# A change to a kernel

A Trainium2 kernel in Tile. Each change is traced through the code before it is run; then its result is given, and at the end why.

## The inputs

From the reference program:

~~~python
D_MODEL = 4096
BATCH = 1
SEQ = 256
DEPTH = 1
D_MIX = D_MODEL
HEAD_DIM = 128
W_A = 3 * D_MIX // 8
W_B = 5 * D_MIX // 16
W_C = D_MIX - W_A - W_B
H_A = W_A // HEAD_DIM
H_B = W_B // HEAD_DIM
CONV_WIDTH = 31
CHUNK = 128
POOL_WINDOWS = (2, 4, 8, 16)
N_POOL_GROUPS = len(POOL_WINDOWS)
C_GROUP = W_C // N_POOL_GROUPS
EPS = 1e-6
COL_WIDTHS = (W_A, W_A, W_A, W_B, W_B, W_B, W_C, W_C)
P_IN = 3 * W_A + 3 * W_B + 2 * W_C
SPLITS = (W_A, 2 * W_A, 3 * W_A, 3 * W_A + W_B, 3 * W_A + 2 * W_B, 3 * W_A + 3 * W_B, 3 * W_A + 3 * W_B + W_C)
kernel_name = "hybrid_conv_gmlp_pool_parallel_heads"
_first_inputs = setup_inputs
_narrow_inputs = setup_inputs
_drawn_inputs = setup_inputs
def setup_inputs(seed: int = 0) -> dict:
    key = jax.random.key(seed)
    ks = jax.random.split(key, 20)
    f32 = jnp.float32
    nrm = lambda k, shape, scale: jax.random.normal(k, shape, f32) * scale
    return {
        "x": nrm(ks[0], (BATCH, SEQ, D_MODEL), 1.0),
        "norm_g": 1.0 + nrm(ks[1], (DEPTH, D_MODEL), 0.02),
        "w_in": nrm(ks[2], (DEPTH, D_MODEL, P_IN), D_MODEL ** -0.5),
        "conv_w": nrm(ks[3], (DEPTH, CONV_WIDTH, W_A), CONV_WIDTH ** -0.5),
        "conv_b": nrm(ks[4], (DEPTH, W_A), 0.02),
        "a_ln_g": 1.0 + nrm(ks[5], (DEPTH, W_A), 0.02),
        "a_ln_b": nrm(ks[6], (DEPTH, W_A), 0.02),
        "a_pw": nrm(ks[7], (DEPTH, W_A, W_A), W_A ** -0.5),
        "b_ln_g": 1.0 + nrm(ks[8], (DEPTH, W_B), 0.02),
        "b_ln_b": nrm(ks[9], (DEPTH, W_B), 0.02),
        "b_ws": nrm(ks[10], (DEPTH, H_B, CHUNK, CHUNK), CHUNK ** -0.5),
        "b_bias": 1.0 + nrm(ks[11], (DEPTH, H_B, CHUNK), 0.02),
        "c_w": nrm(ks[12], (DEPTH, N_POOL_GROUPS, C_GROUP, C_GROUP), C_GROUP ** -0.5),
        "c_scale": 1.0 + nrm(ks[13], (DEPTH, W_C), 0.1),
        "w_out": nrm(ks[14], (DEPTH, D_MIX, D_MODEL), D_MIX ** -0.5),
        "final_g": 1.0 + nrm(ks[15], (D_MODEL,), 0.02),
    }
def setup_inputs(seed=0):
    import zlib
    import numpy as np
    out = dict(_first_inputs(seed))
    spreads = {}
    factors = {'norm_g': 4.441,
     'conv_b': 33.108,
     'a_ln_g': 64.0,
     'a_ln_b': 64.0,
     'b_ln_g': 44.379,
     'b_ln_b': 40.729,
     'b_bias': 31.315,
     'final_g': 7.997,
     'c_scale': 4.339}
    for name, (base, spread) in spreads.items():
        noise = np.random.default_rng([zlib.crc32(name.encode()), seed]).standard_normal(out[name].shape)
        drawn = base * np.exp(spread * noise) if base else spread * noise
        out[name] = __import__('jax').numpy.asarray(drawn.astype(out[name].dtype))
    for name, factor in factors.items():
        out[name] = (out[name] * factor).astype(out[name].dtype)
    return out
def setup_inputs(seed=0):
    out = dict(_narrow_inputs(seed))
    wider = {'a_ln_g': 8.74,
     'a_ln_b': 9.02,
     'b_ln_g': 5.36,
     'b_ln_b': 5.35,
     'b_bias': 5.15,
     'c_scale': 5.21,
     'final_g': 3.18}
    for name, times in wider.items():
        mean = out[name].mean()
        out[name] = (mean + times * (out[name] - mean)).astype(out[name].dtype)
    return out
def setup_inputs(seed=0):
    import zlib
    import numpy as np
    out = dict(_drawn_inputs(seed))
    spreads = {}
    factors = {}
    for name, (base, spread) in spreads.items():
        noise = np.random.default_rng([zlib.crc32(name.encode()), seed]).standard_normal(out[name].shape)
        drawn = base * np.exp(spread * noise) if base else spread * noise
        out[name] = __import__('jax').numpy.asarray(drawn.astype(out[name].dtype))
    for name, factor in factors.items():
        out[name] = (out[name] * factor).astype(out[name].dtype)
    return out
~~~

## The kernel

This version passes the check below.

~~~python
from collections import deque
from contextlib import ExitStack
import numpy as np
import concourse.bass as bass
import concourse.tile as tile
from concourse import mybir
from concourse._compat import with_exitstack
F32 = mybir.dt.float32
F32R = mybir.dt.float32r
AF = mybir.ActivationFunctionType
ALU = mybir.AluOpType
PSUM = bass.MemoryType.PSUM
P = 128
D = 4096
S = 256
W_A, W_B, W_C = 1536, 1280, 1280
TA, TB, TC = W_A // P, W_B // P, W_C // P
KT = D // P
TAPS = 31
PAD = TAPS - 1
CPAD = 16
POOL_WINDOWS = (2, 4, 8, 16)
EPS = 1e-6
GELU_C = 0.044715
GELU_S = 1.5957691216057308
SUB = 1024
HELD = 5
TOKENS_AT = 28
WARM = 10
ISSUE_ORDER = mybir.DependencyInfo(mybir.DependencyClass.NoSync, mybir.DependencyReason.DATA)
OFF = np.cumsum([0, W_A, W_A, W_A, W_B, W_B, W_B, W_C, W_C])
FIRST = [(n, int(OFF[i]) + m * P, 4, m) for m in range(0, TA, 4) for n, i in (("a_val", 0), ("a_glu", 1))]
V_COL = int(OFF[4])
V_CHUNKS = [(0, 512), (512, 512), (1024, 256)]
REST = [
    ("b_u", int(OFF[3]), TB, 0),
    ("b_gate", int(OFF[5]), TB, 0),
    ("c_in", int(OFF[6]), TC, 0),
    ("c_gate", int(OFF[7]), TC, 0),
    ("a_gate", int(OFF[2]), TA, 0),
]
def tiles_of(sections):
    return [(name, first + i, col + i * P) for name, col, n, first in sections for i in range(n)]
def groups_of(sections):
    t = tiles_of(sections)
    return [t[i : i + 4] for i in range(0, len(t), 4)]
C_BLOCKS = {0: [0, 1, 2], 1: [0, 1, 2], 2: [0, 1, 2, 3, 4], 3: [2, 3, 4], 4: [2, 3, 4]}
C_PIECES = [[0, 1], [2], [3, 4]]
FIRST_X = [2, 4, 4, 4, 6, 6, 6]
FIRST_W = [[512, 512, 1024], [1024, 1024], [1024, 1024]]
C_GROUP = W_C // len(POOL_WINDOWS)
PAIRED = [5, 6, 7, 8, 9, 10, 11, 13]
ORDER = [0, 5, 1, 6, 2, 7, 8, 3, 9, 4, 10, 11, 12, 13, 14, 15]
LAST_ORDER = [0, 5, 1, 6, 2, 7, 8, 3, 9, 10, 4, 11, 13, 12, 14, 15]
PN = 0
PCW = PN + KT
PCB = PCW + TA * TAPS
PLG = PCB + TA
PLB = PLG + TA
PCS = PLB + TA
NPAR = PCS + TC
@with_exitstack
def trunk(ctx: ExitStack, tc: tile.TileContext, x, xt, params, w1, wv, w2, w_pw, w_c, w_o, wst, bbias, blg, blb, fg, out):
    nc = tc.nc
    const = ctx.enter_context(tc.tile_pool(name="const", bufs=1))
    acts = ctx.enter_context(tc.tile_pool(name="acts", bufs=1))
    ctx.enter_context(tc.tile_pool(name="edge", bufs=1, side="right")).tile([P, 96], F32, name="edge")
    ring = ctx.enter_context(tc.tile_pool(name="ring", bufs=1, side="right"))
    front_ctx = ExitStack()
    weights = {"raw": front_ctx.enter_context(tc.tile_pool(name="raws", bufs=1, side="right")), "bufs": 4, "more": None, "at": 0}
    gate = front_ctx.enter_context(tc.tile_pool(name="gate", bufs=1, side="right"))
    ps = ctx.enter_context(tc.tile_pool(name="ps", bufs=1, space=PSUM))
    turns = {"acc": deque((1, 2, 3, 4, 6, 8)), "aux": deque((5, 7))}
    def bank(i):
        return ps.tile([P, 512], F32, tag=f"q{i}", name=f"q{i}", bufs=1)
    def in_turn(kind):
        turns[kind].rotate(-1)
        return bank(turns[kind][-1])
    def raw_tile(name):
        return weights["raw"].tile([P, 2048], F32, tag="raw", name=name, bufs=weights["bufs"])
    def f32(ap):
        return ap.bitcast(F32)
    CREDIT = 1100
    urgent, slow = deque(), deque()
    credit, clock, asleep, last_split, last_load = [0], [0], {}, [], []
    def traced():
        return nc.cur_bb.bb.instructions
    def step(q, task):
        at = len(traced())
        try:
            n = next(task)
            if n < 0:
                asleep[task] = clock[0] - n
            else:
                credit[0] -= n
        except StopIteration:
            q.remove(task)
        if q is slow and last_split:
            for ins in traced()[at:]:
                if ins.engine == mybir.EngineType.DVE:
                    tc.add_manual_dep(ins, last_split[0].name, ISSUE_ORDER, reason="no sooner than its share")
    def run_one():
        for q in (urgent, slow):
            for task in q:
                if asleep.get(task, 0) <= clock[0]:
                    step(q, task)
                    return True
                if q is urgent:
                    break
        return False
    def run_beside():
        clock[0] += 1
        credit[0] = min(credit[0] + CREDIT, 2 * CREDIT)
        while credit[0] > 0 and run_one():
            pass
    def finish(task):
        while task in slow:
            step(slow, task)
    def finish_all():
        while urgent or slow:
            clock[0] += 1
            run_one()
    def ew(n, mode=1):
        return int(65 + n / 0.96 / mode)
    def ew3(n):
        return int(130 + n / 0.96)
    E = ew(S)
    WAIT = -3
    AHEAD = 2
    pending = deque()
    def use_next():
        hi, lo, use = pending.popleft()
        use(hi, lo)
    def feed(hi, lo, use):
        pending.append((hi, lo, use))
        if len(pending) > AHEAD:
            use_next()
    def drain():
        while pending:
            use_next()
    class Source:
        def __init__(self, ap, order=None):
            self.ap, self.at = ap, 0
            self.order = deque(order or [])
        def load(self, n, parts=None):
            t = raw_tile("w_raw")
            at = 0
            if self.order:
                self.at = self.order.popleft() * P * 2048
            for w in parts or [n]:
                src = self.ap[self.at : self.at + P * w].rearrange("(p n) -> p n", p=P)
                nc.sync.dma_start(out=t[:, at : at + w], in_=src)
                if last_load:
                    tc.add_manual_dep(traced()[-1], last_load[0].name, ISSUE_ORDER, reason="in the order of use")
                last_load[:] = traced()[-1:]
                self.at += P * w
                at += w
            return t
    def split(raw, parts=1):
        n = raw.shape[-1]
        weights["at"] += 1
        if weights["more"] and weights["at"] % HELD < HELD - 3:
            pool, bufs = weights["more"], HELD - 3
        else:
            pool, bufs = ring, 3
        hi, lo = [pool.tile([P, SUB], F32R, tag=t, name=f"w_{t}", bufs=bufs) for t in ("hi", "lo")]
        for i in range(parts):
            w = slice(i * n // parts, (i + 1) * n // parts)
            nc.scalar.copy(out=hi[:, w], in_=raw[:, w])
            nc.vector.tensor_tensor(out=lo[:, w], in0=raw[:, w], in1=f32(hi[:, w]), op=ALU.subtract)
        last_split[:] = traced()[-1:]
        return hi, lo
    def stream(source, n_k, width, use):
        nk = SUB // width
        per = 2 * nk
        for k0 in range(0, n_k, per):
            raw = source.load(per * width)
            for j in range(0, per, nk):
                hi, lo = split(raw[:, j * width : (j + nk) * width])
                feed(
                    hi.rearrange("p (k w) -> p k w", k=nk),
                    lo.rearrange("p (k w) -> p k w", k=nk),
                    lambda h, l, k=k0 + j: use(k, nk, h, l),
                )
                run_beside()
    par = const.tile([P, NPAR], F32, name="par")
    nc.scalar.dma_start(out=par[:, :KT], in_=params[:, :KT])
    src_w1, src_wv, src_w2 = Source(w1), Source(wv), Source(w2)
    ones = const.tile([P, P], F32, name="ones")
    nc.gpsimd.memset(ones, 1.0)
    ident = const.tile([P, P], F32, name="ident")
    nc.gpsimd.memset(ident, 0.0)
    nc.gpsimd.affine_select(
        out=ident, in_=ident, compare_op=ALU.not_equal, fill=1.0, base=0, pattern=[[-1, P]], channel_multiplier=1
    )
    recip = const.tile([P, CPAD], F32, name="recip")
    for t in range(CPAD):
        nc.gpsimd.memset(recip[:, t : t + 1], 1.0 / (t + 1))
    r_tok = const.tile([P, 2], F32, name="r_tok")
    bias = const.tile([P, TB], F32, name="bias")
    tmp_ctx = ExitStack()
    tmp = tmp_ctx.enter_context(tc.tile_pool(name="tmp", bufs=1))
    def small(name, shape, bufs=2):
        return tmp.tile(shape, F32, tag=name, name=name, bufs=bufs)
    def rsqrt(out_ap, a, n, tag):
        s = small(f"{tag}_s", [P, n], 1)
        nc.scalar.activation(out=s, in_=a, func=AF.Sqrt)
        y = small(f"{tag}_y", [P, n], 1)
        nc.vector.reciprocal(out=y, in_=s)
        nc.vector.tensor_tensor(out=s, in0=y, in1=y, op=ALU.mult)
        nc.vector.tensor_tensor(out=s, in0=s, in1=a, op=ALU.mult)
        nc.vector.tensor_scalar(out=s, in0=s, scalar1=-0.5, scalar2=1.5, op0=ALU.mult, op1=ALU.add)
        nc.vector.tensor_tensor(out=out_ap, in0=y, in1=s, op=ALU.mult)
    warm_ps = in_turn("aux")
    for _ in range(WARM):
        nc.tensor.matmul(warm_ps[:, :P], lhsT=ones, rhs=ones, start=True, stop=True)
    warm = const.tile([P, 1], F32, name="warm")
    nc.scalar.activation(out=warm, in_=ones[:, :1], func=AF.Sigmoid)
    def act_tile():
        return acts.tile([P, 2, 2, P], F32R, tag="act", name="act", bufs=KT)
    def by_token(ap):
        return ap.rearrange("p (c t) -> p c t", c=2)
    def to_act(src, scale=None):
        t = act_tile()
        src = by_token(src)
        if scale is None:
            nc.scalar.copy(out=t[:, :, 0], in_=src)
            nc.vector.tensor_tensor(out=t[:, :, 1], in0=src, in1=f32(t[:, :, 0]), op=ALU.subtract)
        else:
            nc.scalar.activation(out=t[:, :, 0], in_=src, func=AF.Copy, scale=scale)
            nc.vector.scalar_tensor_tensor(
                out=t[:, :, 1], in0=src, scalar=scale, in1=f32(t[:, :, 0]), op0=ALU.mult, op1=ALU.subtract
            )
        return t
    xhl = []
    def load_xt(k0, n):
        raw = raw_tile("x_raw")
        src = xt[k0 * P * S : (k0 + n) * P * S].rearrange("(p n) -> p n", p=P)
        nc.sync.dma_start(out=raw[:, : n * S], in_=src)
        for j in range(n):
            k = k0 + j
            xhl.append(to_act(raw[:, j * S : (j + 1) * S], par[:, PN + k : PN + k + 1]))
    def turned(rows, m):
        ps = in_turn("aux")
        for c in range(2):
            nc.tensor.transpose(ps[:, c * P : (c + 1) * P], rows[:, c, m * P : (m + 1) * P], ident)
        return ps[:, :S]
    def token_factors():
        ssq = small("ssq_x", [P, 2, 2], 1)
        for c in range(2):
            for h in range(2):
                raw = raw_tile("x_rows")
                nc.sync.dma_start(out=raw, in_=x[c * P : (c + 1) * P, h * 2048 : (h + 1) * 2048])
                nc.scalar.activation(out=raw, in_=raw, func=AF.Square, accum_out=ssq[:, c, h : h + 1])
                yield -2
        a = small("a_x", [P, 2], 1)
        nc.vector.tensor_tensor(out=a, in0=ssq[:, :, 0], in1=ssq[:, :, 1], op=ALU.add)
        nc.vector.tensor_scalar(out=a, in0=a, scalar1=1.0 / D, scalar2=EPS, op0=ALU.mult, op1=ALU.add)
        yield -1
        rsqrt(r_tok, a, 2, "rv")
        yield -1
    def rows_product(ps, c, hi, lo, act, i, w0, w, f, l):
        hi, lo = [a[:, i, w0 : w0 + w] if len(a.shape) == 3 else a[:, i] for a in (hi, lo)]
        nc.tensor.matmul(ps[:, :w], lhsT=act[:, c, 0], rhs=hi, start=f, stop=False)
        nc.tensor.matmul(ps[:, :w], lhsT=act[:, c, 0], rhs=lo, start=False, stop=False)
        nc.tensor.matmul(ps[:, :w], lhsT=act[:, c, 1], rhs=hi, start=False, stop=l)
    def project_rows(source, rhs, w, evacuate, done=None):
        acc = []
        n_k = len(rhs)
        def use(k0, nk, hi, lo):
            for c in range(2):
                if k0 == 0:
                    acc.append(in_turn("acc"))
                for i in range(nk):
                    k = k0 + i
                    rows_product(acc[c], c, hi, lo, rhs[k], i, 0, w, k == 0, k == n_k - 1)
            if k0 + nk == n_k:
                evacuate(acc)
            if done:
                done(k0 + nk)
        stream(source, n_k, w, use)
    mid_ctx = ExitStack()
    mid = mid_ctx.enter_context(tc.tile_pool(name="mid", bufs=1))
    c_a = mid.tile([P, TA, S], F32, name="c_a")
    u_b = mid.tile([P, 2, W_B], F32, name="u_b")
    v = mid.tile([P, 2, W_B], F32, tag="m2", name="v")
    ws_sb = gate.tile([P, W_B], F32, tag="m3", name="ws_sb")
    h_a = gate.tile([P, TA, PAD + S], F32, tag="m1", name="h_a")
    late, tasks = {}, {}
    nc.gpsimd.memset(h_a[:, :, :PAD], 0.0)
    def r_of(c):
        return r_tok[:, c : c + 1]
    def normed(out_ap, pss, o, w):
        for c in range(2):
            nc.scalar.activation(out=out_ap[:, c], in_=pss[c][:, o : o + w], func=AF.Copy, scale=r_of(c))
    def sigmoid_of(z, **kw):
        s = small("s", [P, 512], 5)[:, : z.shape[-1]]
        nc.scalar.activation(out=s, in_=z, func=AF.Sigmoid, **kw)
        return s
    def to_channels(rows, out_of, n):
        for m in range(0, n, 2):
            ps = in_turn("aux")
            for i in range(2):
                for c in range(2):
                    at = (2 * i + c) * P
                    nc.tensor.transpose(ps[:, at : at + P], rows[:, c, (m + i) * P : (m + i + 1) * P], ident)
            yield 0
            nc.scalar.copy(out=out_of(m), in_=ps.rearrange("p (m t) -> p m t", m=2))
            yield 0
    def post_val(pss, col, o, w):
        late["hv"] = small("hv", [P, 2, 512], 1)
        normed(late["hv"], pss, o, w)
        yield 0
    def post_glu(pss, col, o, w):
        hv = late["hv"]
        for c in range(2):
            s = sigmoid_of(pss[c][:, o : o + w], scale=r_of(c))
            yield 0
            nc.vector.tensor_tensor(out=hv[:, c], in0=hv[:, c], in1=s, op=ALU.mult)
            yield ew(w)
        yield -1
        first = col // P
        yield from to_channels(hv, lambda m: h_a[:, first + m : first + m + 2, PAD:], w // P)
        slow.append(conv_a(first))
    def gelu(z, n):
        q = small("s", [P, 512], 5)[:, :n]
        nc.scalar.activation(out=q, in_=z, func=AF.Square)
        yield 0
        nc.vector.tensor_scalar(out=q, in0=q, scalar1=GELU_C, scalar2=1.0, op0=ALU.mult, op1=ALU.add)
        nc.vector.tensor_tensor(out=q, in0=q, in1=z, op=ALU.mult)
        yield ew(n, 2) + ew(n)
        nc.scalar.activation(out=q, in_=q, func=AF.Sigmoid, scale=GELU_S)
        yield 0
        nc.vector.tensor_tensor(out=z, in0=z, in1=q, op=ALU.mult)
        yield ew(n)
    def post_u(pss, col, o, w):
        normed(u_b[:, :, col : col + w], pss, o, w)
        yield 0
        for c in range(2):
            yield from gelu(u_b[:, c, col : col + w], w)
    def post_v(pss, col, o, w):
        normed(v[:, :, col : col + w], pss, o, w)
        yield 0
        for c in range(2):
            yield from gelu(v[:, c, col : col + w], w)
        if col + w == W_B:
            slow.appendleft(norm_v())
    def silu(out_ap, ps, c):
        s = sigmoid_of(ps, scale=r_of(c))
        yield 0
        nc.vector.scalar_tensor_tensor(
            out=s if out_ap is None else out_ap, in0=ps, scalar=r_of(c), in1=s, op0=ALU.mult, op1=ALU.mult
        )
        yield ew3(ps.shape[-1])
        return s
    def post_b_gate(pss, col, o, w):
        for c in range(2):
            s = yield from silu(None, pss[c][:, o : o + w], c)
            z = u_b[:, c, col : col + w]
            nc.vector.tensor_tensor(out=z, in0=z, in1=s, op=ALU.mult)
            yield ew(w)
    def post_c_in(pss, col, o, w):
        if "c" not in late:
            finish(tasks["mix"])
            late["c"] = mid.tile([P, TC, CPAD + S], F32, tag="m2", name="c_in")
            late["c_gate"] = gate.tile([P, 2, W_C], F32, tag="m3", name="c_gate")
            nc.gpsimd.memset(late["c"][:, :, :CPAD], 0.0)
        rows = small("hv", [P, 2, 512], 1)
        normed(rows[:, :, :w], pss, o, w)
        yield -1
        first = col // P
        yield from to_channels(rows, lambda m: late["c"][:, first + m : first + m + 2, CPAD:], w // P)
        if col + w == W_C:
            tasks["pool"] = pool_c()
            slow.append(tasks["pool"])
    def post_c_gate(pss, col, o, w):
        for c in range(2):
            yield from silu(late["c_gate"][:, c, col : col + w], pss[c][:, o : o + w], c)
    def post_a_gate(pss, col, o, w):
        if "a_gate" not in late:
            late["a_gate"] = gate.tile([P, 2, W_A], F32, tag="m1", name="a_gate")
        for c in range(2):
            yield from silu(late["a_gate"][:, c, col : col + w], pss[c][:, o : o + w], c)
    POST = {
        "a_val": post_val,
        "a_glu": post_glu,
        "b_u": post_u,
        "b_v": post_v,
        "b_gate": post_b_gate,
        "c_in": post_c_in,
        "c_gate": post_c_gate,
        "a_gate": post_a_gate,
    }
    def sections_of(group):
        out = []
        for name, m, _ in group:
            if out and out[-1][0] == name:
                out[-1][2] += P
            else:
                out.append([name, m * P, P])
        return out
    def evacuate_in(chunk):
        def evacuate(pss):
            while len(urgent) > 3:
                clock[0] += 1
                run_one()
            o = 0
            for name, col, w in chunk:
                urgent.append(POST[name](pss, col, o, w))
                o += w
        return evacuate
    def conv_a(first):
        for m0 in (first, first + 2):
            for j in range(TAPS):
                for m in (m0, m0 + 1):
                    w = par[:, PCW + m * TAPS + j : PCW + m * TAPS + j + 1]
                    src = h_a[:, m, j : j + S]
                    if j == 0:
                        nc.vector.tensor_scalar(
                            out=c_a[:, m], in0=src, scalar1=w, scalar2=par[:, PCB + m : PCB + m + 1], op0=ALU.mult, op1=ALU.add
                        )
                    else:
                        nc.vector.scalar_tensor_tensor(
                            out=c_a[:, m], in0=src, scalar=w, in1=c_a[:, m], op0=ALU.mult, op1=ALU.add
                        )
                yield 2 * ew3(S)
        if first + 4 == TA:
            tasks["norm_a"] = norm_a()
            slow.append(tasks["norm_a"])
    def over_channels(acc):
        ps = in_turn("aux")
        nc.tensor.matmul(ps[:, :S], lhsT=ones, rhs=acc, start=True, stop=True)
        return ps[:, :S]
    def norm_a():
        acc = small("ln_acc", [P, S], 1)
        nc.vector.tensor_tensor(out=acc, in0=c_a[:, 0], in1=c_a[:, 1], op=ALU.add)
        yield E
        for m in range(2, TA):
            nc.vector.tensor_tensor(out=acc, in0=acc, in1=c_a[:, m], op=ALU.add)
            yield E
        yield WAIT
        ps = over_channels(acc)
        yield WAIT
        mu = small("ln_mu", [P, S], 1)
        nc.scalar.activation(out=mu, in_=ps, func=AF.Copy, scale=1.0 / W_A)
        yield E
        acc2 = small("ln_acc", [P, S], 1)
        for m in range(TA):
            nc.vector.tensor_tensor(out=c_a[:, m], in0=c_a[:, m], in1=mu, op=ALU.subtract)
            yield E
            s = acc2 if m == 0 else small("s", [P, 512], 5)[:, :S]
            nc.scalar.activation(out=s, in_=c_a[:, m], func=AF.Square)
            yield E
            if m:
                nc.vector.tensor_tensor(out=acc2, in0=acc2, in1=s, op=ALU.add)
        yield WAIT
        ps = over_channels(acc2)
        yield WAIT
        a = small("ln_mu", [P, S], 1)
        nc.scalar.activation(out=a, in_=ps, func=AF.Copy, scale=1.0 / W_A, bias=EPS)
        yield E
        rs = small("ln_rs", [P, S], 1)
        rsqrt(rs, a, S, "ra")
        yield 6 * E
        for m in range(TA):
            g, b = par[:, PLG + m : PLG + m + 1], par[:, PLB + m : PLB + m + 1]
            z = c_a[:, m]
            nc.vector.tensor_tensor(out=z, in0=z, in1=rs, op=ALU.mult)
            nc.vector.tensor_scalar(out=z, in0=z, scalar1=g, scalar2=b, op0=ALU.mult, op1=ALU.add)
            s = sigmoid_of(z)
            yield E + ew(S, 2)
            nc.vector.tensor_tensor(out=z, in0=z, in1=s, op=ALU.mult)
            yield E
    def norm_v():
        stats = small("bn", [P, 2, len(V_CHUNKS), nc.vector.BN_STATS_DIM], 1)
        mv = small("bn_mv", [P, 2, 2], 1)
        for c in range(2):
            for i, (c0, w) in enumerate(V_CHUNKS):
                nc.vector.bn_stats(out=stats[:, c, i], in_=v[:, c, c0 : c0 + w])
                yield ew(w)
            nc.vector.bn_aggr(out=mv[:, c], in_=stats[:, c])
            yield E // 4
        a = small("bn_a", [P, 2], 1)
        nc.vector.tensor_scalar(out=a, in0=mv[:, :, 1], scalar1=EPS, scalar2=None, op0=ALU.add)
        rs = small("bn_rs", [P, 2], 1)
        rsqrt(rs, a, 2, "rv")
        yield WAIT
        for c0, w in V_CHUNKS:
            gb = {}
            for name, src in (("g", blg), ("b", blb)):
                t = small("gb", [P, 512], 2)
                nc.sync.dma_start(out=t[:, :w], in_=src[c0 : c0 + w].partition_broadcast(P))
                gb[name] = t[:, :w]
            yield 0
            for c in range(2):
                z = v[:, c, c0 : c0 + w]
                nc.vector.scalar_tensor_tensor(out=z, in0=z, scalar=mv[:, c, 0:1], in1=gb["g"], op0=ALU.subtract, op1=ALU.mult)
                yield ew3(w)
                nc.vector.scalar_tensor_tensor(out=z, in0=z, scalar=rs[:, c : c + 1], in1=gb["b"], op0=ALU.mult, op1=ALU.add)
                yield ew3(w)
    def mix_b():
        for h in range(TB):
            at = slice(h * P, (h + 1) * P)
            ps = in_turn("aux")
            nc.tensor.matmul(ps[:, :S], lhsT=ws_sb[:, at], rhs=v[:, :, at], start=True, stop=True)
            yield -2
            z = u_b[:, :, at]
            nc.vector.scalar_tensor_tensor(
                out=z, in0=by_token(ps[:, :S]), scalar=bias[:, h : h + 1], in1=z, op0=ALU.add, op1=ALU.mult
            )
            yield ew3(S)
    def pool_c():
        c = late["c"]
        for m in range(TC):
            halves = [(0, P, (m * P) // C_GROUP)]
            if (m * P) // C_GROUP != (m * P + P - 1) // C_GROUP:
                halves = [(0, 64, (m * P) // C_GROUP), (64, P, (m * P + 64) // C_GROUP)]
            src = c[:, m]
            sums = [src]
            for lvl in range(max(g for _, _, g in halves) + 1):
                step = 1 << lvl
                s = small(f"win{lvl % 2}", [P, CPAD + S], 1)
                nc.vector.tensor_tensor(out=s[:, step:], in0=sums[-1][:, step:], in1=sums[-1][:, : CPAD + S - step], op=ALU.add)
                nc.gpsimd.memset(s[:, :step], 0.0)
                yield E
                sums.append(s)
                for p0, p1, g in halves:
                    if g == lvl:
                        w = POOL_WINDOWS[g]
                        fix = small("fix", [P, CPAD], 2)
                        nc.vector.tensor_tensor(
                            out=fix[p0:p1, : w - 1], in0=s[p0:p1, CPAD : CPAD + w - 1], in1=recip[p0:p1, : w - 1], op=ALU.mult
                        )
                        nc.vector.tensor_tensor(
                            out=c[p0:p1, m, CPAD : CPAD + w - 1],
                            in0=fix[p0:p1, : w - 1],
                            in1=c[p0:p1, m, CPAD : CPAD + w - 1],
                            op=ALU.subtract,
                        )
                        nc.vector.scalar_tensor_tensor(
                            out=c[p0:p1, m, CPAD + w - 1 :],
                            in0=s[p0:p1, CPAD + w - 1 :],
                            scalar=1.0 / w,
                            in1=c[p0:p1, m, CPAD + w - 1 :],
                            op0=ALU.mult,
                            op1=ALU.subtract,
                        )
                        yield E + 150
    load_xt(0, FIRST_X[0])
    first = groups_of(FIRST)
    def first_group():
        acc = [in_turn("acc") for _ in range(2)]
        def use(k0, nk, hi, lo):
            order = [(i, c) for i in range(nk) for c in range(2)]
            for i, c in order:
                rows_product(acc[c], c, hi, lo, xhl[k0 + i], i, 0, 512, k0 + i == 0, k0 + i == KT - 1)
            if k0 + nk == KT:
                evacuate_in(sections_of(first[0]))(acc)
        at = FIRST_X[0]
        pieces = deque(FIRST_X[1:])
        for k0 in range(0, KT, 4):
            raw = src_w1.load(2048, FIRST_W[k0 // 4] if k0 // 4 < len(FIRST_W) else None)
            if pieces:
                load_xt(at, pieces[0])
                at += pieces.popleft()
            for j in (0, 2):
                hi, lo = split(raw[:, j * 512 : (j + 2) * 512], parts=2 if k0 + j == 0 else 1)
                feed(
                    hi.rearrange("p (k w) -> p k w", k=2),
                    lo.rearrange("p (k w) -> p k w", k=2),
                    lambda h, l, k=k0 + j: use(k, 2, h, l),
                )
                run_beside()
            if k0 == TOKENS_AT:
                nc.sync.dma_start(out=par[:, KT:], in_=params[:, KT:])
                nc.sync.dma_start(out=bias, in_=bbias.rearrange("(h p) -> p h", p=P), allow_slow_non_contiguous=True)
                urgent.append(token_factors())
    first_group()
    for group in first[1:]:
        project_rows(src_w1, xhl, 512, evacuate_in(sections_of(group)))
    nc.sync.dma_start(out=ws_sb, in_=wst)
    ws3 = ws_sb.rearrange("q (h p) -> q h p", p=P)
    nc.gpsimd.affine_select(
        out=ws3, in_=ws3, compare_op=ALU.is_ge, fill=0.0, base=0, pattern=[[0, TB], [1, P]], channel_multiplier=-1
    )
    for c0, w in V_CHUNKS:
        project_rows(src_wv, xhl, w, evacuate_in([("b_v", c0, w)]))
    hl = {}
    def convert(k_done):
        while len(hl) < k_done:
            i = len(hl)
            if i < TC:
                if i == 0:
                    finish(tasks["pool"])
                hl[i] = to_act(late["c"][:, i, CPAD:])
            elif i < TC + TA:
                if i == TC:
                    finish(tasks["norm_a"])
                hl[i] = to_act(c_a[:, i - TC])
            else:
                hl[i] = to_act(turned(u_b, i - TA - TC))
            credit[0] -= E
    rest = groups_of(REST)
    for gi, group in enumerate(rest):
        if gi == 5:
            tasks["mix"] = mix_b()
            slow.append(tasks["mix"])
        project_rows(src_w2, xhl, 512, evacuate_in(sections_of(group)), convert if gi == len(rest) - 1 else None)
    drain()
    def finish_urgent():
        while urgent:
            clock[0] += 1
            run_one()
    finish_urgent()
    assert not slow
    mid_ctx.close()
    tmp_ctx.close()
    def back(**kw):
        return ctx.enter_context(tc.tile_pool(bufs=1, reuse_waits="tile", **kw))
    sums = back(name="sums")
    combos = [sums.tile([P, 3, 2, P], F32R, name=f"combo{i}") for i in range(len(PAIRED))]
    d_hl, h_hl = [[hl[i] for i in r] for r in (range(TC), range(TC, TC + TA))]
    y_hl = {i: hl[TA + TC + i] for i in range(TB)}
    def scratch(name):
        return sums.tile([P, 4, 512], F32, tag="sums", name=name, bufs=2)
    def convert_pair(rows, m, k, scale=lambda i: 1.0):
        ps = in_turn("aux")
        for at, (i, c) in enumerate(((0, 1), (0, 0), (1, 0), (1, 1))):
            nc.tensor.transpose(ps[:, at * P : (at + 1) * P], rows[:, c, (m + i) * P : (m + i + 1) * P], ident)
        yield 0
        full = scratch("a_full").rearrange("p b n -> p (b n)").rearrange("p (b t) -> p b t", t=P)
        for i in range(2):
            src = by_token(ps[:, i * S : (i + 1) * S])
            nc.scalar.activation(out=full[:, 3 * i : 3 * i + 2], in_=src, func=AF.Copy, scale=scale(m + i))
        yield 0
        nc.vector.tensor_tensor(out=full[:, 2:6:3], in0=full[:, :1].broadcast_to([P, 2, P]), in1=full[:, 1:5:3], op=ALU.subtract)
        nc.vector.tensor_tensor(out=full[:, 6], in0=full[:, 1], in1=full[:, 5], op=ALU.subtract)
        nc.vector.tensor_tensor(out=full[:, 7], in0=full[:, 3], in1=full[:, 6], op=ALU.subtract)
        y_hl[k], y_hl[k + 1] = act_tile(), act_tile()
        parts = ((y_hl[k], full[:, 1:3]), (y_hl[k + 1], full[:, 3:5]), (combos[PAIRED.index(k // 2)], full[:, 5:8]))
        for t, src in parts:
            nc.scalar.copy(out=t[:, :, 0], in_=src)
        yield E + 2 * ew(P)
        for t, src in parts:
            nc.vector.tensor_tensor(out=t[:, :, 1], in0=src, in1=f32(t[:, :, 0]), op=ALU.subtract)
        yield 2 * E + ew(3 * P)
    def convert_a(m0, m1):
        for m in range(m0, m1, 2):
            k = TB + TC + m
            if k // 2 in PAIRED:
                yield from convert_pair(late["a_gate"], m, k)
                continue
            for i in range(2):
                y_hl[k + i] = to_act(turned(late["a_gate"], m + i))
                yield E
    def convert_c(m0, m1):
        for m in range(m0 // 2 * 2, m1 // 2 * 2, 2):
            yield from convert_pair(late["c_gate"], m, TB + m, lambda i: par[:, PCS + i : PCS + i + 1])
    def load_c(half, g):
        at = half * P * 2176
        raw = raw_tile("w_raw")
        t = raw[:, : 3 * C_GROUP].rearrange("p (k n) -> p k n", k=3)
        own = w_c[at + g * P * 1408 : at + g * P * 1408 + P * 768].rearrange("(p m k n) -> p m k n", p=P, m=2, k=3)
        shared = w_c[at + P * 768 : at + P * 1408].rearrange("(p k n) -> p k n", p=P, k=5)
        for m in range(2):
            nc.sync.dma_start(out=t[:, :, g * 64 + m * P : g * 64 + (m + 1) * P], in_=own[:, m])
        nc.sync.dma_start(out=t[:, :, (1 - g) * 256 : (1 - g) * 256 + 64], in_=shared[:, 2 * g : 2 * g + 3, g * 64 : g * 64 + 64])
        return raw[:, : 3 * C_GROUP]
    def use_c(hi, lo, half, g):
        at = (2 * half + g) * C_GROUP
        for c in range(2):
            ps = in_turn("acc")
            for i in range(3):
                rows_product(ps, c, hi, lo, d_hl[5 * half + 2 * g + i], i, 0, C_GROUP, i == 0, i == 2)
            z = late["c_gate"][:, c, at : at + C_GROUP]
            nc.vector.tensor_tensor(out=z, in0=z, in1=ps[:, :C_GROUP], op=ALU.mult)
        credit[0] -= 2 * ew(C_GROUP)
        urgent.append(convert_c(5 * half + 2 * g, 5 * half + (2, 5)[g]))
    for half in range(2):
        for g in range(2):
            hi, lo = [t[:, : 3 * C_GROUP].rearrange("p (k n) -> p k n", k=3) for t in split(load_c(half, g))]
            feed(hi, lo, lambda h, l, half=half, g=g: use_c(h, l, half, g))
            run_beside()
    def evacuate_pw(c0):
        def evacuate(pss):
            for c in range(2):
                z = late["a_gate"][:, c, c0 : c0 + 512]
                nc.vector.tensor_tensor(out=z, in0=z, in1=pss[c], op=ALU.mult)
            credit[0] -= 2 * ew(512)
            urgent.append(convert_a(c0 // P, c0 // P + 4))
        return evacuate
    src_pw = Source(w_pw)
    weights["more"] = back(name="more")
    for c0 in range(0, W_A, 512):
        project_rows(src_pw, h_hl, 512, evacuate_pw(c0))
    outp = fin = xn = ssq = None
    def branches_done():
        nonlocal outp, fin, xn, ssq
        finish_all()
        assert len(y_hl) == KT
        front_ctx.close()
        weights.update(raw=back(name="raws2"), bufs=3)
        outp = back(name="outp")
        xn = outp.tile([P, 2, D], F32, name="xn")
        fin = back(name="fin")
        ssq = fin.tile([P, 2, 9], F32, name="ssq")
        nc.scalar.activation(out=ssq[:, 0, 8:9], in_=ones[:, :1], func=AF.Sqrt)
    LAST = D - 512
    fg_bc = {}
    def load_rows(c0):
        at = len(traced())
        fg_bc[c0] = outp.tile([P, 512], F32, tag="fg", name="fg_bc", bufs=2)
        nc.sync.dma_start(out=fg_bc[c0], in_=fg[c0 : c0 + 512].partition_broadcast(P))
        nc.sync.dma_start(out=xn[:, :, c0 : c0 + 512], in_=x[:, c0 : c0 + 512].rearrange("(c p) d -> p c d", p=P))
        for ins in traced()[at:]:
            if ins.engine == mybir.EngineType.SP:
                tc.add_manual_dep(ins, last_load[0].name, ISSUE_ORDER, reason="behind the weights")
    def add_rows(c, ps, c0, w, i):
        z = xn[:, c, c0 : c0 + w]
        nc.vector.tensor_tensor(out=z, in0=ps, in1=z, op=ALU.add)
        nc.scalar.activation(out=ps, in_=z, func=AF.Square, accum_out=ssq[:, c, i : i + 1])
        return z
    def rows_done(c, ps, c0):
        z = add_rows(c, ps, c0, 512, c0 // 512)
        nc.vector.tensor_tensor(out=z, in0=z, in1=fg_bc[c0], op=ALU.mult)
    def product(q, a, w, j, f, l):
        hi, lo = [t[:, j * 512 : (j + 1) * 512] for t in w]
        nc.tensor.matmul(q, lhsT=a[:, 0], rhs=hi, start=f, stop=False)
        nc.tensor.matmul(q, lhsT=a[:, 0], rhs=lo, start=False, stop=False)
        nc.tensor.matmul(q, lhsT=a[:, 1], rhs=hi, start=False, stop=l)
    PLAIN = [[2, 3], [4, 8]]
    def paired_columns(g, last=False):
        q, begun, left, held = {}, set(), {}, []
        for p in range(KT // 2):
            for i in (1, 5, 6, 7, 2, 3, 4) if p in PAIRED else (2, 4, 3, 8):
                left[i] = left.get(i, 0) + (1 if p in PAIRED else 2)
        order = LAST_ORDER if last else ORDER
        final_pair = [p for p in order if p in PAIRED][-1]
        holds = [(p, h) for p in order for h in range(2)][-HELD:] if last else []
        def into(i, a, w, j):
            if i not in q:
                q[i] = bank(i)
            left[i] -= 1
            product(q[i], a, w, j, i not in begun, left[i] == 0)
            begun.add(i)
        def plain(p, h, w):
            if (p, h) in holds:
                held.append((p, h, w))
            for c in range(1 if held else 2):
                for j in range(2):
                    into(PLAIN[c][h], y_hl[2 * p + j][:, c], w, j)
                if p == order[-1] and not held:
                    rows_done(c, q[PLAIN[c][h]], (g + h) * 512)
        def seven(p, products, w):
            i = PAIRED.index(p)
            k, l = y_hl[2 * p], y_hl[2 * p + 1]
            for j, n in enumerate(products):
                a = {1: k[:, 0], 2: l[:, 0], 3: combos[i][:, 2], 4: l[:, 1], 5: combos[i][:, 0], 6: combos[i][:, 1], 7: k[:, 1]}[n]
                into(n, a, w, j)
            if p == final_pair and products == (6, 4):
                between()
        def between():
            s = scratch("c_sums")
            v, y = s[:, 0], s[:, 1]
            x11, x12 = [xn[:, 0, (g + h) * 512 : (g + h + 1) * 512] for h in range(2)]
            x21, x22 = [xn[:, 1, (g + h) * 512 : (g + h + 1) * 512] for h in range(2)]
            nc.scalar.copy(out=v, in_=q[1])
            nc.vector.tensor_tensor(out=x11, in0=q[1], in1=x11, op=ALU.add)
            nc.vector.tensor_tensor(out=v, in0=q[6], in1=v, op=ALU.subtract)
            nc.vector.tensor_tensor(out=y, in0=q[5], in1=v, op=ALU.add)
            nc.vector.tensor_tensor(out=v, in0=q[7], in1=v, op=ALU.add)
            nc.vector.tensor_tensor(out=x22, in0=q[7], in1=x22, op=ALU.add)
            nc.vector.tensor_tensor(out=x21, in0=x21, in1=v, op=ALU.subtract)
            nc.vector.tensor_tensor(out=x12, in0=x12, in1=y, op=ALU.add)
            nc.vector.tensor_tensor(out=x22, in0=x22, in1=y, op=ALU.add)
        for n, p in enumerate(order):
            if g == 0 and n == 2:
                branches_done()
            if n == 4:
                load_rows(g * 512)
                load_rows((g + 1) * 512)
            raw = raw_tile("w_raw")
            for h in range(2):
                at = ((g + h) * 8 + p // 2) * P * 2048
                src = w_o[at : at + P * 2048].rearrange("(p n) -> p n", p=P)
                nc.sync.dma_start(out=raw[:, h * 1024 : (h + 1) * 1024], in_=src[:, (p % 2) * 1024 : (p % 2 + 1) * 1024])
                tc.add_manual_dep(traced()[-1], last_load[0].name, ISSUE_ORDER, reason="in the order of use")
                last_load[:] = traced()[-1:]
            if p not in PAIRED:
                for h in range(2):
                    feed(*split(raw[:, h * 1024 : (h + 1) * 1024]), lambda a, b, p=p, h=h: plain(p, h, (a, b)))
                    run_beside()
                continue
            w = raw.rearrange("p (b n) -> p b n", b=4)
            s = scratch("w_sums")
            w57 = s[:, :2]
            nc.vector.tensor_tensor(out=w57, in0=w[:, 0::3], in1=w[:, 2:3].broadcast_to([P, 2, 512]), op=ALU.add)
            feed(*split(raw[:, :1024]), lambda a, b, p=p: seven(p, (1, 2), (a, b)))
            run_beside()
            nc.vector.tensor_tensor(out=s[:, 2], in0=s[:, 0], in1=w[:, 3], op=ALU.add)
            nc.vector.tensor_tensor(out=s[:, 3], in0=s[:, 2], in1=w[:, 1], op=ALU.add)
            feed(*split(raw[:, 1536:]), lambda a, b, p=p: seven(p, (3,), (a, b)))
            run_beside()
            flat = s.rearrange("p b n -> p (b n)")
            feed(*split(flat[:, :1024]), lambda a, b, p=p: seven(p, (5, 7), (a, b)))
            feed(*split(flat[:, 1024:]), lambda a, b, p=p: seven(p, (6, 4), (a, b)))
        if not last:
            return
        drain()
        rows_done(0, q[2], D - 1024)
        mean = mean_so_far(0, 7)
        add_rows(0, q[3], LAST, 512, 7)
        finish_rows(0, mean, 7, [512, 1024, 512, 1024, 512, 512])
        for h in range(2):
            parts = [(p, w) for p, i, w in held if i == h]
            out_q = q[PLAIN[1][h]]
            for p, w in parts:
                for j in range(2):
                    product(out_q, y_hl[2 * p + j][:, 1], w, j, False, p == parts[-1][0] and j == 1)
            if h == 0:
                rows_done(1, out_q, D - 1024)
        mean = mean_so_far(1, 7)
        add_rows(1, out_q, LAST, 512, 7)
        finish_rows(1, mean, 7, [512, 1024, 1024, 1024, 512])
    def mean_so_far(c, n):
        a = fin.tile([P, 1], F32, tag="fin_a", name="fin_a", bufs=2)
        nc.vector.tensor_reduce(out=a, in_=ssq[:, c, :n], axis=mybir.AxisListType.X, op=ALU.add)
        nc.vector.tensor_scalar(out=a, in0=a, scalar1=1.0 / D, scalar2=EPS, op0=ALU.mult, op1=ALU.add)
        return a
    def finish_rows(c, mean, i, pieces):
        a, y, s = [fin.tile([P, 1], F32, tag=f"fin_{n}", name=f"fin_{n}", bufs=2) for n in "mys"]
        nc.vector.tensor_scalar(out=a, in0=ssq[:, c, i : i + 1], scalar1=1.0 / D, scalar2=mean, op0=ALU.mult, op1=ALU.add)
        nc.scalar.activation(out=s, in_=a, func=AF.Sqrt)
        nc.vector.reciprocal(out=y, in_=s)
        nc.vector.tensor_scalar(out=s, in0=y, scalar1=y, scalar2=a, op0=ALU.mult, op1=ALU.mult)
        nc.vector.tensor_scalar(out=s, in0=s, scalar1=-0.5, scalar2=1.5, op0=ALU.mult, op1=ALU.add)
        nc.vector.tensor_tensor(out=y, in0=y, in1=s, op=ALU.mult)
        at = 0
        for i, w in enumerate(pieces):
            z = xn[:, c, at : at + w]
            if c == 0 and i in (1, 3):
                nc.scalar.activation(out=z, in_=z, func=AF.Copy, scale=y)
            elif at < LAST:
                nc.vector.tensor_scalar_mul(z, z, y)
            else:
                nc.vector.scalar_tensor_tensor(out=z, in0=z, scalar=y, in1=fg_bc[LAST], op0=ALU.mult, op1=ALU.mult)
            nc.sync.dma_start(out=out[c * P : (c + 1) * P, at : at + w], in_=z)
            at += w
    for g in range(0, 8, 2):
        paired_columns(g, g == 6)
def _blocks(w, width, per):
    k = w.shape[0] // P
    return w.reshape(k // per, per, P, width).transpose(0, 2, 1, 3).reshape(-1)
def _stationary(w, groups):
    return [_blocks(np.concatenate([w[:, c : c + P] for _, _, c in g], axis=1), P * len(g), 2048 // (P * len(g))) for g in groups]
def _layout(inputs):
    a = {k: np.asarray(v) for k, v in inputs.items()}
    x = np.ascontiguousarray(a["x"][0])
    xt = x.T.reshape(KT, P, S)
    pieces, at = [], 0
    for n in FIRST_X:
        pieces.append(xt[at : at + n].transpose(1, 0, 2).reshape(-1))
        at += n
    def cols(v):
        return v.reshape(-1, P).T
    params = np.concatenate(
        [
            cols(a["norm_g"][0]),
            a["conv_w"][0].reshape(TAPS, TA, P).transpose(2, 1, 0).reshape(P, TA * TAPS),
            cols(a["conv_b"][0]),
            cols(a["a_ln_g"][0]),
            cols(a["a_ln_b"][0]),
            cols(a["c_scale"][0]),
        ],
        axis=1,
    )
    w_in, w_out, pw, cw = a["w_in"][0], a["w_out"][0], a["a_pw"][0], a["c_w"][0]
    cblocks = []
    for half in range(2):
        full = np.zeros((640, 640), cw.dtype)
        for g in range(2):
            full[g * 320 : (g + 1) * 320, g * 320 : (g + 1) * 320] = cw[2 * half + g]
        for piece in C_PIECES:
            b = [full[k * P : (k + 1) * P, m * P : (m + 1) * P] for m in piece for k in C_BLOCKS[m]]
            cblocks.append(np.concatenate(b, axis=1).reshape(-1))
    w1 = _stationary(w_in, groups_of(FIRST))
    w1_first = []
    for i, parts in enumerate(FIRST_W):
        block = w1[0][i * P * 2048 : (i + 1) * P * 2048].reshape(P, 2048)
        w1_first += [c.reshape(-1) for c in np.split(block, np.cumsum(parts)[:-1], axis=1)]
    w1_first.append(w1[0][len(FIRST_W) * P * 2048 :])
    order = np.concatenate([np.arange(W_A, D), np.arange(W_A)])
    w_o = w_out[order]
    return {
        "x": x,
        "xt": np.concatenate(pieces),
        "params": np.ascontiguousarray(params),
        "w1": np.concatenate(w1_first + w1[1:]),
        "wv": np.concatenate([_blocks(w_in[:, V_COL + c0 : V_COL + c0 + w], w, 2048 // w) for c0, w in V_CHUNKS]),
        "w2": np.concatenate(_stationary(w_in, groups_of(REST))),
        "w_pw": np.concatenate([_blocks(pw[:, g : g + 512], 512, 4) for g in range(0, W_A, 512)]),
        "w_c": np.concatenate(cblocks),
        "w_o": np.concatenate([_blocks(w_o[:, c : c + 512], 512, 4) for c in range(0, D, 512)]),
        "wst": np.ascontiguousarray(a["b_ws"][0].transpose(2, 0, 1).reshape(P, TB * P)),
        "bbias": np.ascontiguousarray(a["b_bias"][0].reshape(-1)),
        "blg": np.ascontiguousarray(a["b_ln_g"][0]),
        "blb": np.ascontiguousarray(a["b_ln_b"][0]),
        "fg": np.ascontiguousarray(a["final_g"]),
    }
def kernel(**inputs):
    import concourse.bacc as _bacc
    from concourse.bass_utils import run_bass_kernel_spmd as _run
    nc = _bacc.Bacc("TRN2", target_bir_lowering=False, num_devices=1)
    arrays, args = {}, []
    for name, a in _layout(inputs).items():
        arrays[f"in_{name}_dram"] = a
        args.append(nc.dram_tensor(f"in_{name}_dram", a.shape, mybir.dt.from_np(a.dtype), kind="ExternalInput").ap())
    args.append(nc.dram_tensor("out_0_dram", (S, D), F32, kind="ExternalOutput").ap())
    with tile.TileContext(nc) as tc:
        trunk(tc, *args)
    r = _run(nc, [arrays], core_ids=[0])
    return r.results[0]["out_0_dram"].reshape(1, S, D)
~~~

## The check

Each version is built for the chip and then run in the instruction-level simulator with its race detector on. The run must end, and the outputs must be finite and agree with the reference within bounds. A version can fail by a data race, a semaphore race, a deadlock, NaN or inf, wrong values, a read of memory that it has not written, or a refusal by the build. The simulator fills memory that was never written with NaN and refuses most reads of bytes that still belong to an earlier tile. Tile gives a tile its slot at its first write; tiles of one tag take their slots in the order in which the code first writes them, while other ready work may be reordered; a deadlock over slots is found when the kernel is built. The race detector takes semaphore waits and drains, with what follows from them, as order. Queue order serves between TensorE's matmuls and transposes, except in the row-tile case below; on another engine it does not order a compute instruction's write after an earlier compute instruction's read, whatever the distance. It also counts as data races, when nothing orders them, two engines on one PSUM bank and 32-partition quadrant, reads included; two matmuls from different row tiles of one tiling mode into one bank and quadrant; and two Pool instructions in which different Q7 cores both read or both write the same 16 partitions, the cores being counted from each operand's start partition. A wait on an engine's compute instruction covers its earlier compute instructions. Most reads of SBUF or PSUM bytes last written under another tensor's name are refused, padding included.

## Change 1, to the kernel above

~~~diff
--- before.py
+++ after.py
@@ -49,9 +49,9 @@
 FIRST_X = [2, 4, 4, 4, 6, 6, 6]
 FIRST_W = [[512, 512, 1024], [1024, 1024], [1024, 1024]]
 C_GROUP = W_C // len(POOL_WINDOWS)
-PAIRED = [5, 6, 7, 8, 9, 10, 11, 13]
-ORDER = [0, 5, 1, 6, 2, 7, 8, 3, 9, 4, 10, 11, 12, 13, 14, 15]
-LAST_ORDER = [0, 5, 1, 6, 2, 7, 8, 3, 9, 10, 4, 11, 13, 12, 14, 15]
+PAIRED = [5, 6, 7, 8, 9, 10, 11, 12, 13]
+ORDER = [0, 5, 1, 6, 7, 2, 8, 9, 3, 10, 11, 4, 12, 13, 14, 15]
+LAST_ORDER = [0, 5, 6, 1, 7, 8, 2, 9, 10, 3, 11, 12, 13, 4, 14, 15]
 PN = 0
 PCW = PN + KT
 PCB = PCW + TA * TAPS
@@ -709,19 +709,17 @@
     fg_bc = {}
     def load_rows(c0):
         at = len(traced())
-        fg_bc[c0] = outp.tile([P, 512], F32, tag="fg", name="fg_bc", bufs=2)
-        nc.sync.dma_start(out=fg_bc[c0], in_=fg[c0 : c0 + 512].partition_broadcast(P))
         nc.sync.dma_start(out=xn[:, :, c0 : c0 + 512], in_=x[:, c0 : c0 + 512].rearrange("(c p) d -> p c d", p=P))
         for ins in traced()[at:]:
             if ins.engine == mybir.EngineType.SP:
                 tc.add_manual_dep(ins, last_load[0].name, ISSUE_ORDER, reason="behind the weights")
-    def add_rows(c, ps, c0, w, i):
+    def add_rows(c, ps, c0, w, i, minus=False):
         z = xn[:, c, c0 : c0 + w]
-        nc.vector.tensor_tensor(out=z, in0=ps, in1=z, op=ALU.add)
+        nc.vector.tensor_tensor(out=z, in0=ps, in1=z, op=ALU.subtract if minus else ALU.add)
         nc.scalar.activation(out=ps, in_=z, func=AF.Square, accum_out=ssq[:, c, i : i + 1])
         return z
-    def rows_done(c, ps, c0):
-        z = add_rows(c, ps, c0, 512, c0 // 512)
+    def rows_done(c, ps, c0, minus=False):
+        z = add_rows(c, ps, c0, 512, c0 // 512, minus)
         nc.vector.tensor_tensor(out=z, in0=z, in1=fg_bc[c0], op=ALU.mult)
     def product(q, a, w, j, f, l):
         hi, lo = [t[:, j * 512 : (j + 1) * 512] for t in w]
@@ -729,8 +727,13 @@
         nc.tensor.matmul(q, lhsT=a[:, 0], rhs=lo, start=False, stop=False)
         nc.tensor.matmul(q, lhsT=a[:, 1], rhs=hi, start=False, stop=l)
     PLAIN = [[2, 3], [4, 8]]
+    seeded = {}
+    def seed(i, c, c0):
+        seeded[i] = bank(i)
+        nc.scalar.copy(out=seeded[i], in_=xn[:, c, c0 : c0 + 512])
     def paired_columns(g, last=False):
-        q, begun, left, held = {}, set(), {}, []
+        q, begun, left, held = dict(seeded), set(seeded), {}, []
+        seeded.clear()
         for p in range(KT // 2):
             for i in (1, 5, 6, 7, 2, 3, 4) if p in PAIRED else (2, 4, 3, 8):
                 left[i] = left.get(i, 0) + (1 if p in PAIRED else 2)
@@ -750,7 +753,9 @@
                 for j in range(2):
                     into(PLAIN[c][h], y_hl[2 * p + j][:, c], w, j)
                 if p == order[-1] and not held:
-                    rows_done(c, q[PLAIN[c][h]], (g + h) * 512)
+                    rows_done(c, q[PLAIN[c][h]], (g + h) * 512, (c, h) == (1, 0) and g > 0)
+                    if not last:
+                        seed(PLAIN[c][h], c, (g + 2 + h) * 512)
         def seven(p, products, w):
             i = PAIRED.index(p)
             k, l = y_hl[2 * p], y_hl[2 * p + 1]
@@ -760,10 +765,18 @@
             if p == final_pair and products == (6, 4):
                 between()
         def between():
+            x11, x12 = [xn[:, 0, (g + h) * 512 : (g + h + 1) * 512] for h in range(2)]
+            x21, x22 = [xn[:, 1, (g + h) * 512 : (g + h + 1) * 512] for h in range(2)]
+            if g > 0:
+                nc.scalar.copy(out=x21, in_=q[1])
+                nc.scalar.copy(out=x11, in_=q[1])
+                nc.vector.tensor_tensor(out=x21, in0=q[6], in1=x21, op=ALU.subtract)
+                nc.vector.tensor_tensor(out=x12, in0=q[5], in1=x21, op=ALU.add)
+                nc.vector.tensor_tensor(out=x21, in0=q[7], in1=x21, op=ALU.add)
+                nc.vector.tensor_tensor(out=x22, in0=q[7], in1=x12, op=ALU.add)
+                return
             s = scratch("c_sums")
             v, y = s[:, 0], s[:, 1]
-            x11, x12 = [xn[:, 0, (g + h) * 512 : (g + h + 1) * 512] for h in range(2)]
-            x21, x22 = [xn[:, 1, (g + h) * 512 : (g + h + 1) * 512] for h in range(2)]
             nc.scalar.copy(out=v, in_=q[1])
             nc.vector.tensor_tensor(out=x11, in0=q[1], in1=x11, op=ALU.add)
             nc.vector.tensor_tensor(out=v, in0=q[6], in1=v, op=ALU.subtract)
@@ -777,8 +790,8 @@
             if g == 0 and n == 2:
                 branches_done()
             if n == 4:
-                load_rows(g * 512)
-                load_rows((g + 1) * 512)
+                for c0 in range(g * 512 + (1024 if g else 0), min(D, (g + 4) * 512), 512):
+                    load_rows(c0)
             raw = raw_tile("w_raw")
             for h in range(2):
                 at = ((g + h) * 8 + p // 2) * P * 2048
@@ -786,6 +799,11 @@
                 nc.sync.dma_start(out=raw[:, h * 1024 : (h + 1) * 1024], in_=src[:, (p % 2) * 1024 : (p % 2 + 1) * 1024])
                 tc.add_manual_dep(traced()[-1], last_load[0].name, ISSUE_ORDER, reason="in the order of use")
                 last_load[:] = traced()[-1:]
+            if n == order.index(final_pair) + 2:
+                s = scratch("fg_bc")
+                nc.sync.dma_start(out=s[:, :2].rearrange("p b n -> p (b n)"), in_=fg[g * 512 : (g + 2) * 512].partition_broadcast(P))
+                tc.add_manual_dep(traced()[-1], last_load[0].name, ISSUE_ORDER, reason="in the order of use")
+                fg_bc.update({(g + h) * 512: s[:, h] for h in range(2)})
             if p not in PAIRED:
                 for h in range(2):
                     feed(*split(raw[:, h * 1024 : (h + 1) * 1024]), lambda a, b, p=p, h=h: plain(p, h, (a, b)))
@@ -818,7 +836,7 @@
                 for j in range(2):
                     product(out_q, y_hl[2 * p + j][:, 1], w, j, False, p == parts[-1][0] and j == 1)
             if h == 0:
-                rows_done(1, out_q, D - 1024)
+                rows_done(1, out_q, D - 1024, True)
         mean = mean_so_far(1, 7)
         add_rows(1, out_q, LAST, 512, 7)
         finish_rows(1, mean, 7, [512, 1024, 1024, 1024, 512])
~~~

### Trace

1. The diff, hunk by hunk.
 - `PAIRED` gains 12, giving nine entries, and `ORDER` and `LAST_ORDER` are permuted. This touches `combos` (3072 B each), `convert_a` and `holds`.
 - `load_rows` loses the `fg` tile in `outp`.
 - `add_rows` and `rows_done` gain `minus`.
 - New `seeded` and `seed` write PSUM tags q2, q3, q4, q8 from `xn`. `q` and `begun` now start from `seeded`.
 - `plain` calls `seed` after `rows_done`.
 - `between` has a short form for g > 0 that overwrites `xn`.
 - `load_rows` runs over four column blocks at g = 0 and two later.
 - `fg_bc` becomes a scratch tile of tag `sums`.
 - The last `rows_done(1, ...)` takes `True`.

2. Space. Combos grow by 3072 B, to 27648.
 - Phase with `more` and the front pools: const about 3040, acts 65536, edge 384, ring 24576, raws 32768, gate 10240 + 13728, sums 27648 + 16384, more 16384. The sum is 210688.
 - Later phase: raws and gate (56736) leave, while raws2 24576, xn 32768 and fin about 352 enter. The sum is 211648.
 - The unchanged kernel's later phase holds 3072 less in combos and 4096 more in `fg`, which is 212672.
 - Against the trn2 figure of about 208 KiB usable, which the Trainium skill gives on its SBUF page, both new totals fit.

3. Are the operands for pair 12 present? k = 24 gives m = 4 in `convert_a(4, 8)`, which steps m = 4, 6. `convert_pair` then fills `y_hl[24]`, `y_hl[25]` and `combos[7]`; m = 6 gives p = 13 and `combos[8]`. `branches_done` still runs at n = 2 with 0 and 5 in front, as in the old order. The pair's producers are in place.

4. Is any held entry a paired one? The last five of `[(p, h) ...]` over `LAST_ORDER` are (4,1), (14,0), (14,1), (15,0), (15,1), since the tail is 13, 4, 14, 15. All are plain, so `holds` is consistent with `plain`.

5. Can the scratch slots block? In group 0, `w_sums` for 12 and 13 take the two slots. `c_sums` is first written when (6,4) of pair 13 is used, which is at n = 14, h = 1. `fg_bc` follows at n = 15 in the slot of pair 13, whose splits are traced at n = 13. The readers of `fg_bc` are the `rows_done` calls of p = 15, used at n = 0 of the next group. The next `w_sums` comes at n = 1, so this order has no cycle. In the last group the tile is loaded at n = 14 and is not displaced afterwards.

6. Are the rows that `seed` copies loaded? `load_rows` at g = 0 covers columns 0 to 2047, and the first seeds read 1024 and 1536. At g = 2 the range is 2048 to 3071, which the seeds for group 4 read. These columns are written under `xn` before the reads.

7. When is `seeded` consumed, and when is it filled? It is consumed at entry:
 `q, begun, left, held = dict(seeded), set(seeded), {}, []` and `seeded.clear()`.
 It is filled inside `plain` under `if p == order[-1] and not held`. `plain` is not called when it is fed: `feed` appends, then runs `use_next()` only if `len(pending) > AHEAD`, with `AHEAD = 2`.
 Group 0 by hand:
 - after n = 14, pending is 14h0, 14h1;
 - n = 15, h = 0 uses 14h0, and h = 1 uses 14h1;
 - pending at the end is 15h0, 15h1.
 The function then meets `if not last: return`, and `drain()` stands after that line. So both closures of p = 15 are still pending when `paired_columns(2)` is entered.

8. Following that into group 2. At entry `seeded` is empty, so `q = {}` and `begun` is empty. At n = 0 the feed of 0h0 uses 15h0 of group 0, which calls `seed(2, 0, 1024)` and `seed(4, 1, 1024)`. The feed of 0h1 uses 15h1 and calls `seed(3, ...)` and `seed(8, ...)`. Those four tiles sit in `seeded` while group 2 already owns its empty dict. At n = 1 plain 0h0 of group 2 is used: `into(2, ...)` finds `i not in q`, takes `bank(2)` afresh and starts with `start=True`. The seed of x is therefore absent from group 2's sums. The new `between` has `nc.scalar.copy(out=x21, in_=q[1])`, which also erases x in `xn`, so the values of group 2 would lack the residual.

9. Does a stage before the values stop first? At entry of group 4, `dict(seeded)` picks up the four tiles seeded during group 2's n = 0, with `begun` = {2, 4, 3, 8}. Call the q2 one T1. The order of q2 tiles in the code is:
 - group 0's tile;
 - T1, written by `nc.scalar.copy`;
 - T2, group 2's tile from `into`;
 - T3, a seed written at group 4's n = 0.
 Each comes from `bank(i)` with `bufs=1`. Group 4 then issues matmuls into T1, because `q[2]` is T1 and `2 in q`.

10. What releases T1? A tile's slot returns only after all its accessors, and those now include group 4's matmuls. T2 needs that single slot for its first write, the matmul of plain 0h0 in group 2. Could group 4's matmuls run ahead of T2? Their moving operands are `hi` and `lo` tiles of ring and `more`, with three and two buffers per tag, first written in code order. Group 2's splits come before group 4's in those tags, and group 2's `into(2, ...)` matmuls must read them before their slots free. Those matmuls wait for T2, T2 waits for T1, and T1 waits for group 4. The wait closes into a cycle on every schedule. Banks 3, 4 and 8 behave likewise.

11. Remaining places. ScalarE writing a seed into PSUM is fp32, which the Trainium skill's PSUM page allows. Its bits are set by the previous group's matmuls, so accumulation on it would be possible were it used in time. In the g > 0 `between`, every VectorE instruction has one PSUM input and one SBUF input. `outp` still holds `xn`, and the final read `fg_bc[LAST]` has its entry from group 6's update.

12. Weighing. The certain fault is that `seeded` is read one group too early, because two uses remain pending across the call. It yields a slot cycle over tag q2 (and its fellows), which the build would find before any value is computed. The missing residual of group 2 in step 8 would give wrong values, but only in a version that could be scheduled. The forecast is a deadlock found at build, with wrong values as the alternative.

Verdict before the run: it deadlocks (chance of passing: 3 in 100).

### Result

The version deadlocked.

~~~text
DeadlockException: Deadlock detected!
Tile q2_8716 (needed by I-8717, InstMatmult from kernel.py::726) is waiting for a slot of tag 'q2' (without tag= or offset=, a tile's tag is its name) of pool 'ps' (bufs=1); all of that tag's slots are held by q2_8668.
Tile q4_8723 (needed by I-8724, InstMatmult from kernel.py::726) is waiting for a slot of tag 'q4' (without tag= or offset=, a tile's tag is its name) of pool 'ps' (bufs=1); all of that tag's slots are held by q4_8679.
Tile q3_8736 (needed by I-8737, InstMatmult from kernel.py::726) is waiting for a slot of tag 'q3' (without tag= or offset=, a tile's tag is its name) of pool 'ps' (bufs=1); all of that tag's slots are held by q3_8694.
Tile q8_8743 (needed by I-8744, InstMatmult from kernel.py::726) is waiting for a slot of tag 'q8' (without tag= or offset=, a tile's tag is its name) of pool 'ps' (bufs=1); all of that tag's slots are held by q8_8705.
Tile w_hi_8761 (needed by I-8763, InstTensorCopy from kernel.py::169) is waiting for a slot of tag 'hi' of pool 'ring' (bufs=3); all of that tag's slots are held by w_hi_8655, w_hi_8681, w_hi_8712.
Tile w_hi_8817 (needed by I-8819, InstTensorCopy from kernel.py::169) is waiting for a slot of tag 'hi' of pool 'more' (bufs=2); all of that tag's slots are held by w_hi_8732, w_hi_8799.
Tile w_raw_8896 (needed by I-8897, InstDMACopy from kernel.py::799) is waiting for a slot of tag 'raw' of pool 'raws2' (bufs=3); all of that tag's slots are held by w_raw_8768, w_raw_8794, w_raw_8852.
Tile w_sums_8855 (needed by I-8856, InstTensorTensor from kernel.py::815) is waiting for a slot of tag 'sums' of pool 'sums' (bufs=2); all of that tag's slots are held by w_sums_8710, w_sums_8797.
If the tiles on a line above must be live at the same time, raise bufs= for their tag or give some of them another tag.
  line 937, in kernel: with tile.TileContext(nc) as tc:
~~~

## Trying a fix

Steps 7 to 10 found it. q2_8668, q4_8679, q3_8694 and q8_8705 are the seeds from group 0's pending closures; q2_8716, q4_8723, q3_8736 and q8_8743 are group 2's fresh banks. `into` must fetch each seed at first use, after those closures; draining early is unnecessary.

~~~diff
--- before.py
+++ after.py
@@ -733,6 +733,5 @@
         nc.scalar.copy(out=seeded[i], in_=xn[:, c, c0 : c0 + 512])
     def paired_columns(g, last=False):
-        q, begun, left, held = dict(seeded), set(seeded), {}, []
-        seeded.clear()
+        q, begun, left, held = {}, set(), {}, []
         for p in range(KT // 2):
             for i in (1, 5, 6, 7, 2, 3, 4) if p in PAIRED else (2, 4, 3, 8):
@@ -743,5 +742,7 @@
         def into(i, a, w, j):
             if i not in q:
-                q[i] = bank(i)
+                if i in seeded:
+                    begun.add(i)
+                q[i] = seeded.pop(i) if i in seeded else bank(i)
             left[i] -= 1
             product(q[i], a, w, j, i not in begun, left[i] == 0)
~~~

Pending uses are taken first in, first out, so both closures of p = 15 fill all four seeds before the next group's first `into`. Each seed then belongs to the adjacent group and its bank order has no cycle. The new risk is the start=False matmul onto a ScalarE copy: the previous group set those bits over 128 partitions and 512 columns. The residual and the minus sign in the short `between` recount correctly, so a pass is likely. Chance of passing: 88 in 100.

The patched version stopped with an error in the simulator.

~~~text
RuntimeError: I-8716: start=False matmul into q2_8668 outside an open accumulation group in that PSUM bank (none started, already stopped, or the data belongs to another group): missing start=True?
~~~

### A second try, on top of the first

The slot cycle is gone; a second fault it hid now shows. I-8716 is group 2's first product into q2_8668, the tile that `seed` fills by `nc.scalar.copy`. That copy opens no accumulation group. Group 0's group in bank q2 ended with the stop that `left[2] == 0` gave, and it belonged to another tile. Since `begun` holds 2, `product` passes start=False, which the simulator refuses. Banks 3, 4 and 8 have the same fault. Passing start=True there would overwrite the seed. The repair has to open the group with x itself, in all four banks: the Trainium skill's PSUM page advises putting a nonzero seed through TensorE by an identity matmul. `ident` is still live in `const`, and its product with 512 columns of `xn` is those columns. With start=True and stop=False the group stays open until the last product.

~~~diff
--- before.py
+++ after.py
@@ -731,5 +731,5 @@
     def seed(i, c, c0):
         seeded[i] = bank(i)
-        nc.scalar.copy(out=seeded[i], in_=xn[:, c, c0 : c0 + 512])
+        nc.tensor.matmul(seeded[i], lhsT=ident, rhs=xn[:, c, c0 : c0 + 512], start=True, stop=False)
     def paired_columns(g, last=False):
         q, begun, left, held = {}, set(), {}, []
~~~

Each of the 12 seeds (four banks, three group boundaries) now starts a group in its own bank, and the next group's products add to it until the last product. No tile or space is added. The risks are an F32 matmul and F32R products in one accumulation group, and a later value fault not yet reached. The kernel already uses F32 matmuls with `ones`, and the residual signs recount correctly, so both risks look small. Chance of passing: 87 in 100.

The patched version passed the check.

The run confirms both patches together, in the simulator and not on a chip. The slot cycle is cured and each seed opens its own group; the first patch alone did not pass, and the second was not run without the first. The ScalarE copies are given up for 12 TensorE products. "`into` must fetch each seed" is too strong: running the pending uses before `seeded` is read would do. "The repair has to open the group with x itself" also: x could be added in `between` or `rows_done`.

## Why change 1 failed

A slot returns only after all accessors of its tile, and tiles of one tag are first written in code order. Here each bank tag has `bufs=1`. Before the change every group took its own banks in `into`, so no group took over a bank tile that another group's pending uses had written.

The second fault has another rule: the simulator takes a start=False matmul such as this kernel's only inside an accumulation group open in that bank, and a ScalarE write opens none. Before the change each bank's first product had start=True. On trn2, as the Trainium skill's PSUM page has it, a matmul without `first_mm` adds to engine-written data where the bit is set, and `last_mm` has no observable effect. The refusal therefore does not show that a chip would have lost these seeds; the identity matmul does not depend on bits left by earlier work.

The trace in hindsight. The forecast of a deadlock found at build was right. Step 7 decided it, by running `feed` across the return and finding 15h0 and 15h1 still pending; steps 9 and 10 turned that into the slot cycle.

Step 1 is false in one count: "four column blocks at g = 0 and two later". Groups 2 and 4 load two each, but at g = 6 the range starts at 3072 + 1024 = 4096 and is empty. The verdict does not rest on it.

Step 11 judged the ScalarE seed by its bits alone: "accumulation on it would be possible were it used in time". Once the first patch used it in time, the simulator refused it for want of an open group. The missing residual of step 8 was never run, since the failing version was not scheduled; the patched version keeps the short `between`, and there the seeds carry x.

To carry over. When a change hands state from one loop pass to the next through deferred callbacks, count how many callbacks are still queued where the state is read. If a single-slot tile is picked up one pass late, look for the next tile of its tag that must be written before that late use. Where start=False products are to add to a seed, check that a matmul with start=True and stop=False put the seed there: it opens the accumulation group for want of which this simulator refused the seeds here, and the result then does not rest on bits left by earlier work.
